# A change to a kernel

A Trainium2 kernel in Tile. Each change is traced through the code before it is run; then its result is given, and at the end why.

## The inputs

From the reference program:

~~~python
D_MODEL = 1024
BATCH = 1
SEQ = 1024
DEPTH = 1
N_MIXERS = 4
GROUP_W = D_MODEL // N_MIXERS
HEAD_DIM = 64
N_HEADS = GROUP_W // HEAD_DIM
S5_GROUP_CH = 16
S5_GROUPS = GROUP_W // S5_GROUP_CH
S5_STATE = 64
RET_CHUNK = 128
ROPE_BASE = 10000.0
RWKV_LORA_W = 64
RWKV_LORA_A = 64
RWKV_LORA_V = 32
RWKV_LORA_G = 128
RWKV_GN_EPS = 64e-5
SB_BLOCK = 128
D_FF = 4 * D_MODEL
NORM_EPS = 1e-6
OFF_S5 = 0
OFF_RET = OFF_S5 + GROUP_W
OFF_SB = OFF_RET + 4 * GROUP_W
OFF_RW = OFF_SB + 3 * GROUP_W
N_RW0 = 3 * GROUP_W + RWKV_LORA_W + RWKV_LORA_A + RWKV_LORA_G
N_IN0 = OFF_RW + N_RW0
N_IN = N_IN0 + RWKV_LORA_V
kernel_name = "hybrid_s5_retnet_rwkv7_stickbreak_trunk"
~~~

The reference program's inputs, by name, type and shape:

~~~text
x: float32 [1, 1024, 1024]
norm_mix_pre: float32 [1, 1024]
norm_mix_post: float32 [1, 1024]
norm_ffn_pre: float32 [1, 1024]
norm_ffn_post: float32 [1, 1024]
w_in_first: float32 [1024, 3072]
w_in_rest: float32 [0, 1024, 3104]
w_out: float32 [1, 1024, 1024]
s5_a_re: float32 [1, 16, 64]
s5_a_im: float32 [1, 16, 64]
s5_log_dt: float32 [1, 16]
s5_b_re: float32 [1, 16, 64, 16]
s5_b_im: float32 [1, 16, 64, 16]
s5_c_re: float32 [1, 16, 16, 64]
s5_c_im: float32 [1, 16, 16, 64]
s5_d: float32 [1, 256]
s5_glu_w1: float32 [1, 256, 256]
s5_glu_w2: float32 [1, 256, 256]
rw_mu: float32 [1, 1024]
rw_vres_mu: float32 [0, 32]
rw_w0: float32 [1, 256]
rw_w2: float32 [1, 64, 256]
rw_a0: float32 [1, 256]
rw_a2: float32 [1, 64, 256]
rw_g2: float32 [1, 128, 256]
rw_v0: float32 [0, 256]
rw_v2: float32 [0, 32, 256]
rw_k_k: float32 [1, 256]
rw_k_a: float32 [1, 256]
rw_r_k: float32 [1, 256]
rw_ln_w: float32 [1, 256]
rw_ln_b: float32 [1, 256]
w_up: float32 [1, 1024, 4096]
w_down: float32 [1, 4096, 1024]
~~~

## The kernel

This version passes the check below. Parts that the changes do not touch are left out, as marked.

~~~python
import math
from collections import deque
from contextlib import ExitStack
import numpy as np
import concourse.bass as bass
import concourse.tile as tile
from concourse import mybir
from concourse._compat import with_exitstack
F32 = mybir.dt.float32
F32R = mybir.dt.float32r
I32 = mybir.dt.int32
BF16 = mybir.dt.bfloat16
AF = mybir.ActivationFunctionType
ALU = mybir.AluOpType
PSUM = bass.MemoryType.PSUM
DRAM = bass.MemoryType.DRAM
S = 1024
D = 1024
DFF = 4096
NK = D // 128
CW = math.exp(-0.5)
L = 64
NCH = S // L
# ... lines 24 to 41 left out
PK = _packs()
PACKS = ("pkc", "pk", "pk2", "pkr", "pks", "pkg")
WIDTH = {k: sum(w for (q, w) in PK.values() if q == k) for k in PACKS}
OFF = {}
# ... lines 46 to 53 left out
class Banks:
    def __init__(self, pool, groups):
        self.pool, self.free = pool, {}
        n = 0
        for k, c in groups.items():
            self.free[k] = deque(range(n, n + c))
            n += c
    def get(self, group, shape, name="ps", hold=False):
        q = self.free[group]
        b = q.popleft()
        if not hold:
            q.append(b)
        ap = self.pool.tile(list(shape), F32, name=f"{name}_b{b}", tag=f"b{b}", bufs=1)
        return (ap, b) if hold else ap
    def back(self, group, b):
        self.free[group].append(b)
    def move(self, a, b, n=None):
        q = self.free.setdefault(b, deque())
        for _ in range(len(self.free[a]) if n is None else n):
            q.append(self.free[a].popleft())
class Arena:
    def __init__(self, pool, prefix, groups):
        self.pool, self.free, self.held = pool, {}, {}
        n = 0
        for k, c in groups.items():
            self.free[k] = deque(f"{prefix}{n + i}" for i in range(c))
            n += c
    def get(self, group, shape, dtype=F32, name="t"):
        tag = self.free[group].popleft()
        ap = self.pool.tile(list(shape), dtype, name=f"{name}_{tag}", tag=tag, bufs=1)
        self.held[id(ap)] = (ap, tag, group)
        return ap
    def put(self, *aps):
        for ap in aps:
            _, tag, group = self.held.pop(id(ap))
            self.free[group].append(tag)
    def move(self, a, b, n=None):
        q = self.free.setdefault(b, deque())
        n = len(self.free[a]) if n is None else n
        for _ in range(n):
            q.append(self.free[a].popleft())
def load_pack(nc, g, I, k, tile):
    nc.sync.dma_start(tile, I[k])
    for n, (o, w) in OFF.items():
        if PK[n][0] == k:
            setattr(g, n, tile[:, o:o + w])
def mm3(nc, ps, ah, al, bh, bl, start, stop, T=None, **k):
    T = T or nc.tensor
    return [T.matmul(ps, ah, bh, start=start, stop=False, **k),
            T.matmul(ps, ah, bl, start=False, stop=False, **k),
            T.matmul(ps, al, bh, start=False, stop=stop, **k)]
class Pace:
    def __init__(self, tc):
        self.tc, self.marks, self.gen, self.n, self.gate = tc, [], None, 0, None
    def mark(self, ins):
        self.marks.append(ins.ins.name)
        return ins
    def behind(self, instrs):
        if self.gate is not None:
            for i in instrs:
                self.tc.add_manual_dep(i.ins, self.gate, mybir.DependencyInfo(
                    mybir.DependencyClass.NoSync, mybir.DependencyReason.DATA), reason="pace")
    def fill(self, n):
        for _ in range(n):
            if next(self.gen, self) is self:
                break
            self.n += 1
def in_turn(tc, instrs):
    for a, b in zip(instrs, instrs[1:]):
        tc.add_manual_dep(b.ins, a.ins.name, mybir.DependencyInfo(
            mybir.DependencyClass.NoSync, mybir.DependencyReason.DATA), reason="turn")
class Traced:
    def __init__(self, t):
        self.t, self.ins = t, None
    def matmul(self, *a, **k):
        self.ins = self.t.matmul(*a, **k)
        return self.ins
    def transpose(self, *a, **k):
        self.ins = self.t.transpose(*a, **k)
        return self.ins
def flat(ap):
    return ap.rearrange("p a b -> p (a b)")
def rstd(nc, pool, ssq, n, eps, tag, r=None, fused=True):
    v = nc.vector
    sh = list(ssq.shape)
    a = pool.tile(sh, F32, name="rn_a", tag=tag + "a")
    v.tensor_scalar(a, ssq, 0.5 / n, 0.5 * eps, ALU.mult, ALU.add)
    r = pool.tile(sh, F32, name="rn_r", tag=tag + "r") if r is None else r
# ... lines 142 to 144 left out
    t = pool.tile(sh, F32, name="rn_t", tag=tag + "t")
# ... lines 146 to 153 left out
def norm_in(tc, g, I, between):
    nc = tc.nc
    V, A, T, P, SY = nc.vector, nc.scalar, nc.tensor, nc.gpsimd, nc.sync
    M = g.M
# ... lines 158 to 160 left out
    def load(a, b):
        for i in range(a, b):
            SY.dma_start(xs[i], I["x"][i * 128:i * 128 + 128, :])
# ... lines 164 to 168 left out
    for i0, n in ((0, 2), (2, 2), (4, 4)):
        for p in range(i0, i0 + n, 2):
            ssq = g.sm.tile([128, 2], F32, name="ssq")
            for q in range(2):
                jk = g.jk.tile([128, D], BF16, name="jk")
                A.activation(jk, xs[p + q], AF.Square, accum_out=ssq[:, q:q + 1])
            if n == 2:
                r = g.sm.tile([128, 2], F32, name="rs")
# ... lines 177 to 198 left out
def weight_tile(tc, g, src, group, shape, hi_eng, lo_eng, spare=False):
    nc = tc.nc
    M = g.M
# ... lines 202 to 213 left out
def proj_ch(tc, g, I, col, sink, w=None, parts=(512, 512)):
    nc = tc.nc
    wh, wl = w or weight_tile(tc, g, I["w_in"][col // 128], "W", [128, NK, 128], *g.we)
    o = 0
    for n in parts:
        t, c = divmod(o, 512)
        if c == 0:
            ps = g.B.get("mm", [128, 512], "mm")
        ts = slice(o, o + n)
        o += n
        for k in range(NK):
            g.pace.behind(mm3(nc, ps[:, c:c + n], wh[:, k], wl[:, k], g.hh[k][:, ts], g.hl[k][:, ts],
                              k == 0, k == NK - 1))
            if k == NK - 1 and o % 512 == 0:
                sink(t, ps)
                if t == 1:
                    g.M.put(wh, wl)
            yield
def proj_tok(tc, g, I, idx, sel, sink):
    nc = tc.nc
    ws = [weight_tile(tc, g, I["w_in2"][idx, h], "W", [128, 4, 256], *g.we, h == 0) for h in range(2)]
    for u0 in range(0, 8, 2):
        ps = g.B.get("mm", [128, 2, 256], "mm")
        for q, u, k in ((q, u, 4 * q + j) for q in range(2) for u in range(2) for j in range(4)):
            wh, wl = ws[q]
            g.pace.behind(mm3(nc, ps[:, u], sel(g.hh[k], u0 + u), sel(g.hl[k], u0 + u), wh[:, k % 4], wl[:, k % 4],
                              u == 0 and k == 0, k == NK - 1, skip_group_check=True))
            if k % 2:
                if u == 1 and k == NK - 1:
                    sink(u0, ps)
                if u0 == 6 and u == 1 and k % 4 == 3:
                    g.M.put(wh, wl)
                yield
def sink_plain(tc, g, dst):
    nc = tc.nc
    def f(t, ps):
        s = g.M2.get("st", [128, 512], F32, "stg")
        nc.scalar.activation(s, ps, AF.Copy)
        nc.sync.dma_start(dst[:, t * 512:(t + 1) * 512], s)
        g.M2.put(s)
    return f
def sink_split(tc, g, dh, dl, eng="A"):
    nc = tc.nc
    def f(t, ps):
        h = g.M2.get("st", [128, 512], F32R, "sth")
        l = g.M2.get("st", [128, 512], F32R, "stl")
        if eng == "A":
            nc.scalar.activation(h, ps, AF.Copy)
        else:
            nc.vector.tensor_copy(h, ps)
        nc.vector.tensor_tensor(l, ps, h.bitcast(F32), ALU.subtract)
        nc.sync.dma_start(dh[:, t * 512:(t + 1) * 512], h.bitcast(F32))
        nc.sync.dma_start(dl[:, t * 512:(t + 1) * 512], l.bitcast(F32))
        g.M2.put(h, l)
    return f
def sink_tok(tc, g, dst):
    nc = tc.nc
    def f(u0, ps):
        s = g.M2.get("st", [128, 2, 256], F32, "stg")
        nc.scalar.activation(s, ps, AF.Copy)
        nc.sync.dma_start(dst[:, u0:u0 + 2, :], s)
        g.M2.put(s)
    return f
def sink_shift(tc, g, a, xs):
    nc = tc.nc
    mu, omu = g.mu[:, a:a + 1], g.omu[:, a:a + 1]
    def f(t, ps):
        o = t * 512
        am = nc.scalar.activation(xs[:, o:o + 512], ps, AF.Copy, scale=omu)
        g.dmark = nc.vector.scalar_tensor_tensor(xs[:, o + 1:o + 512], ps[:, 0:511], mu, xs[:, o + 1:o + 512], ALU.mult, ALU.add)
        g.sunk[a, t] = am.ins, g.dmark.ins
        if t == 0:
            f.last = g.sm.tile([128, 1], F32, name="last", bufs=3)
            nc.scalar.activation(f.last, ps[:, 511:512], AF.Copy, scale=mu)
        else:
            nc.vector.tensor_tensor(xs[:, 512:513], xs[:, 512:513], f.last, ALU.add)
    return f
def rwkv_gates(tc, g, t, m, wa):
    nc = tc.nc
    V, A, T = nc.vector, nc.scalar, nc.tensor
# ... lines 294 to 308 left out
def rwkv_decays(tc, g, sg):
    for q in range(2):
        tc.nc.vector.tensor_tensor_scan(sg[:, q * 256:q * 256 + 256], g.rmask, sg[:, q * 256:q * 256 + 256], 0.0,
                                        ALU.mult, ALU.add)
def rwkv_norms(tc, g, t, m, k_):
    nc = tc.nc
    sq = g.M2.get("e", [128, 512], F32, "e_sq")
    nc.scalar.activation(sq, k_[:, t * 512:t * 512 + 512], AF.Square, scale=g.k_k[:, m:m + 1])
    ps = g.B.get("sp", [128, 512], "ew")
    nc.tensor.matmul(ps, g.bones, sq)
    nc.scalar.activation(sq, ps, AF.Ln, bias=g.tiny)
    return sq
def rwkv_elem(tc, g, t, m, gates, sq, xs):
    nc = tc.nc
    V, A, T, P, SY = nc.vector, nc.scalar, nc.tensor, nc.gpsimd, nc.sync
    M2 = g.M2
    ts = slice(t * 512, t * 512 + 512)
    def c3(x):
        return x.rearrange("p (c t) -> p c t", t=L)
    rr, kk, vv = (x[:, ts] for x in xs)
    sg, aa = gates
    AR, BK = g.AR[m][t], g.BK[m][t]
# ... lines 331 to 334 left out
    A.activation(ip, sg, AF.Exp, scale=CW)
    V.scalar_tensor_tensor(sq, sq, 1e6, kk, ALU.min, ALU.mult)
    k3, p3, i3 = c3(sq), c3(pp), c3(ip)
    V.scalar_tensor_tensor(AR[:, :, 0, 1:L], k3[:, :, 1:L], g.nk_k[:, m:m + 1], p3[:, :, 0:L - 1], ALU.mult, ALU.mult)
# ... lines 339 to 350 left out
def rwkv_bonus(tc, g, t, m, xs):
    nc = tc.nc
    V, T, SY = nc.vector, nc.tensor, nc.sync
    ts = slice(t * 512, t * 512 + 512)
    rr, kk, vv = (x[:, ts] for x in xs)
    V.scalar_tensor_tensor(kk, rr, g.r_k[:, m:m + 1], kk, ALU.mult, ALU.mult)
    ps = g.B.get("sp", [128, 512], "ew")
    T.matmul(ps, g.bones, kk)
    bo = g.M2.get("e", [128, 512], F32, "e_bo")
    V.tensor_tensor(bo, ps, vv, ALU.mult)
    SY.dma_start(g.d_bo[m * 128:(m + 1) * 128, ts], bo)
    g.M2.put(bo)
def rwkv_values(tc, g, t, vs):
    nc = tc.nc
    A, T, P = nc.scalar, nc.tensor, nc.gpsimd
# ... lines 366 to 379 left out
def rwkv_inverse(tc, g, t):
    nc = tc.nc
    V, A, T, P, SY = nc.vector, nc.scalar, nc.tensor, nc.gpsimd, nc.sync
# ... lines 383 to 441 left out
def rwkv_gram(tc, g, c):
    nc = tc.nc
    V, A, T = nc.vector, nc.scalar, nc.tensor
# ... lines 445 to 463 left out
HS = [slice(0, 64), slice(64, 128)]
MH = [(m, h) for m in range(2) for h in range(2)]
def open_bank(T, ps, ops):
    for m, h in MH:
        last = T.matmul(ps[HS[h], m], *ops(m, h), start=m == 0, stop=False, skip_group_check=True)
    return last
def add_bank(T, ps, ops):
    for m, h in MH:
        last = T.matmul(ps[HS[h], m], *ops(m, h), start=False, stop=True, skip_group_check=True)
    return last
def rwkv_values_part(tc, g, c, gram):
    Gr, u, UV = gram[0], c % 2, g.UV[c // 4][:, c % 4]
    ps = g.B.get("rw", [128, 2, 64], "cr")
    open_bank(tc.nc.tensor, ps, lambda m, h: (Gr[h][:, u, m, 0:64], UV[:, m, HS[h]]))
    return ps
def rwkv_chain(tc, g, c, gram, nxt):
    nc = tc.nc
    V, A, T, P = nc.vector, nc.scalar, nc.tensor, nc.gpsimd
# ... lines 482 to 484 left out
    UV, ST = g.UV[c // 4][:, c % 4], g.ST
# ... lines 486 to 488 left out
    rt = g.sm.tile([128, 2, 64], F32, name="rt")
    A.activation(rt, ps, AF.Copy)
    if c < NCH - 1:
        sp = g.sm.tile([128, 2, 64], F32, name="SP")
        P.tensor_tensor(sp, ST, g.PL[:, :, c].unsqueeze(2).to_broadcast([128, 2, 64]), ALU.mult)
    g.pace.gate = g.pace.marks[-1]
    g.pace.fill(g.nf[0])
    ps = g.B.get("rw", [128, 2, 64], "cu")
    for m, h in MH:
# ... lines 498 to 500 left out
    V.tensor_copy(UV[64:128, :, 64:128], ps[64:128])
    g.pace.gate = g.pace.marks[-1]
    g.pace.fill(g.nf[1])
    if c < NCH - 1:
        ps = g.B.get("rw", [128, 2, 64], "cs")
# ... lines 506 to 508 left out
        g.ST = g.sm.tile([128, 2, 64], F32, name="ST", bufs=4)
# ... lines 510 to 518 left out
    A.activation(g.y[:, :, cc * 64:cc * 64 + 64], ps, AF.Copy)
    g.pace.gate = g.pace.marks[-1]
    g.pace.fill(g.nf[2])
def rwkv_out(tc, g, t, yt):
    nc = tc.nc
    V, A, T, P, SY = nc.vector, nc.scalar, nc.tensor, nc.gpsimd, nc.sync
    M = g.M
    ts = slice(t * 512, t * 512 + 512)
    def psw():
        return g.B.get("sp", [128, 512], "ow")
# ... lines 529 to 551 left out
class Stick:
    def __init__(self, tc, g):
        self.tc, self.g = tc, g
        self.kk = [g.M.get("sb", [128, S], F32R, "sbk") for _ in range(4)]
        self.q, self.be, self.wt = {}, {}, {}
        self.queries(0)
        self.vsb = [g.M.get("sb", [128, 4, 256], F32, "vsb") for _ in range(2)]
    def load(self, half):
        g, SY = self.g, self.tc.nc.sync
        cs = slice(512 * half, 512 * half + 512)
        for h in range(4):
            for b in range(2):
                SY.dma_start(self.kk[h][64 * b:64 * b + 64, cs].bitcast(F32), g.d_sk[b, 64 * h:64 * h + 64, cs])
        SY.dma_start(self.vsb[half], g.d_vs[:, 4 * half:4 * half + 4])
    def queries(self, i):
        g, SY = self.g, self.tc.nc.sync
        q = self.q[i] = g.M.get("sb", [128, 8, 128], F32R, "sbq")
        sq = g.d_sq.rearrange("l (h p) t -> p (l h) t", p=64)
        if i:
            for b in range(2):
                SY.dma_start(q[64 * b:64 * b + 64].bitcast(F32), sq[:, :, i * 128:i * 128 + 128])
            return
        for m in range(2):
            for l in range(2):
                for b in range(2):
                    x = slice(4 * l + 2 * m, 4 * l + 2 * m + 2)
                    SY.dma_start(q[64 * b:64 * b + 64, x].bitcast(F32), sq[:, x, 0:128])
    def weights(self, s):
        tc, g = self.tc, self.g
        nc = tc.nc
        V, A, T, SY = nc.vector, nc.scalar, nc.tensor, nc.sync
        M = g.M
        i, h = divmod(s, 4)
        nk = (i + 1) * 128
        q, kk = self.q[i], self.kk[h]
        be = self.be[s] = M.get("sb", [128, S], F32, "be")
        om = M.get("sb", [128, S], F32, "om")
        for b0 in range(0, nk, 512):
            n = min(512, nk - b0)
            z = g.B.get("sz", [128, 512], "z")
            T.matmul(z[:, 0:n], q[:, h], kk[:, b0:b0 + n], start=True, stop=False)
            last = b0 + n == nk
            x = T.matmul(z[:, 0:n], q[:, 4 + h], kk[:, b0:b0 + n], start=False, stop=not last)
            if last:
                x = T.matmul(z[:, n - 128:n], g.identr, g.sbnegr, start=False, stop=True)
            A.activation(om[:, b0:b0 + n], z[:, 0:n], AF.Sigmoid, scale=-0.125)
            A.activation(be[:, b0:b0 + n], z[:, 0:n], AF.Sigmoid, scale=0.125)
        g.pace.mark(x)
        rev = om[:, 0:nk][:, ::-1]
        V.tensor_tensor_scan(rev, rev, rev, 1.0, ALU.mult, ALU.bypass)
        (nc.gpsimd if h == 3 else V).tensor_tensor(be[:, 0:nk - 1], be[:, 0:nk - 1], om[:, 1:nk], ALU.mult)
        M.put(om)
        if h == 3:
            M.put(q)
    def turn(self, s):
        tc, g = self.tc, self.g
        nc = tc.nc
        i = s // 4
        be = self.be.pop(s)
        wt = self.wt[s] = g.M.get("sb", [128, 8, 128], F32, "wt")
        for b0 in range(0, i + 1, 4):
            n = min(4, i + 1 - b0)
            ps = g.B.get("sw", [128, 4, 128], "wtp")
            for u in range(n):
                x = nc.tensor.transpose(ps[:, u], be[:, (b0 + u) * 128:(b0 + u + 1) * 128], g.ident)
            nc.scalar.activation(wt[:, b0:b0 + n], ps[:, 0:n], AF.Copy)
        g.pace.mark(x)
        g.M.put(be)
    def values(self, s):
        tc, g = self.tc, self.g
        nc = tc.nc
        M = g.M
        i, h = divmod(s, 4)
        pr = h // 2
        if pr == 0:
            self.av = g.B.get("sb", [128, 2, 128], "av")
        wts = [self.wt.pop(s - 1), self.wt.pop(s)]
        for kb in range(i + 1):
            for hi in range(2):
                c = 64 * (2 * pr + hi)
                x = nc.tensor.matmul(self.av[64 * hi:64 * hi + 64, pr], self.vsb[kb // 4][:, kb % 4, c:c + 64],
                                     wts[hi][:, kb], start=kb == 0, stop=kb == i)
        g.pace.mark(x)
        M.put(*wts)
        if pr == 1:
            o = M.get("sb", [128, 2, 128], F32, "sbo")
            nc.vector.tensor_copy(o, self.av)
            nc.sync.dma_start(g.d_mx[768:1024, i * 128:i * 128 + 128].rearrange("(r p) t -> p r t", p=128), o)
            M.put(o)
    def done(self):
        self.g.M.put(*self.kk, *self.vsb)
def retention(tc, g, I):
    nc = tc.nc
    V, A, T, P, SY = nc.vector, nc.scalar, g.T, nc.gpsimd, nc.sync
    M, M2 = g.M, g.M2
    G = "rt"
# ... lines 648 to 701 left out
    for n0 in (0, 4):
# ... lines 703 to 718 left out
        for u0 in (0, 2):
            smt = M.get(G, [128, 2, 2, 2, 128], F32, "rsm")
            pss = [g.B.get("rt", [128, 2, 2, 128], "rs") for _ in range(2)]
            for u in range(2):
                ns = slice((n0 + u0 + u) * 128, (n0 + u0 + u) * 128 + 128)
                for m, h in MH:
                    T.matmul(pss[h][:, u, m], k[m][HS[h], ns], q[m][HS[h], ns])
            for h in range(2):
                V.tensor_tensor(smt[:, :, :, h], pss[h], g.dm.rearrange("p (m h i) -> p h m i", m=2, h=2)[:, h]
# ... lines 728 to 776 left out
def cmul(*a, **k):
    for _ in cmul_steps(*a, **k):
        pass
def s5_params(tc, g, I, tp):
    nc = tc.nc
    V, A, T, P, SY = nc.vector, nc.scalar, nc.tensor, nc.gpsimd, nc.sync
    M = g.M
    cnt = [0]
    def tl(n=8, dt=F32):
        cnt[0] += 1
        return tp.tile([128, n], dt, name=f"s5t{cnt[0]}")
    def ts(i0, a, b, o0=ALU.mult, o1=ALU.add):
        o = tl()
        V.tensor_scalar(o, i0, a, b, o0, o1)
        return o
    def tt(a, b, op):
        o = tl()
        V.tensor_tensor(o, a, b, op)
        return o
    def stt(a, s, b, o0, o1):
        o = tl()
        V.scalar_tensor_tensor(o, a, s, b, o0, o1)
        return o
    MAGIC = 12582912.0
    def horner(z, cs):
        t = ts(z, cs[0], None, ALU.mult, ALU.bypass)
        for cc in cs[1:]:
            t = stt(t, cc, z, ALU.add, ALU.mult)
        return t
    def expm1(x):
        x = ts(x, 88.0, -87.0, ALU.min, ALU.max)
        n = ts(x, 1.0 / math.log(2.0), MAGIC, ALU.mult, ALU.add)
        n = ts(n, MAGIC, None, ALU.subtract, ALU.bypass)
# ... lines 810 to 870 left out
    def b3(x, k):
        return x.unsqueeze(2).to_broadcast([128, 8, k])
    def v3(x, k):
        return x[:, 0:8 * k].rearrange("p (t k) -> p t k", k=k)
# ... lines 875 to 881 left out
    pr = tp.tile([128, 8, 9], F32, name="s5pr")
    pi = tp.tile([128, 8, 9], F32, name="s5pi")
# ... lines 884 to 891 left out
    def b4p(x, lo, hi, rev):
        y = x[:, :, lo:hi]
        if rev:
            y = y[:, :, ::-1]
        return y.unsqueeze(3).to_broadcast([128, 8, 8, 16])
    def b4c(x):
        return x.unsqueeze(2).to_broadcast([128, 8, 8, 16])
    def v4(x):
        return x.rearrange("p (t j c) -> p t j c", t=8, j=8)
# ... lines 901 to 945 left out
def s5_main(tc, g, I):
    nc = tc.nc
    V, A, T, P, SY = nc.vector, nc.scalar, g.T, nc.gpsimd, nc.sync
    M, M2 = g.M, g.M2
    G = "s5"
    def psw(sh=(128, 4, 128), name="s5p"):
        return g.B.get("rt", list(sh), name)
    RC, RS = (M.get(G, [128, 8, 128], F32, n) for n in ("RC", "RS"))
# ... lines 954 to 969 left out
    QT = [M.get(G, [128, 8, 128], F32, "QT") for _ in range(2)]
    for ri in range(2):
        SY.dma_start(flat(QT[ri]), g.d_qt[ri])
    def b3(x, k):
        return x.unsqueeze(2).to_broadcast([128, 8, k])
    def v3(x, k):
        return x[:, 0:8 * k].rearrange("p (t k) -> p t k", k=k)
# ... lines 977 to 983 left out
    RH = M.get(G, [128, 8, 128], F32, "RH")
# ... lines 985 to 987 left out
    X = [M.get(G, [128, 8, 128], F32, "s5x") for _ in range(2)]
    for ri in range(2):
        V.memset(X[ri][:, :, 0:1], 0.0)
    for t0 in (0, 4):
        ts = slice(t0, t0 + 4)
        E = []
# ... lines 994 to 1001 left out
        Z = [M2.get("e", [128, 4, 128], F32, "s5z") for _ in range(2)]
# ... lines 1003 to 1022 left out
    CA = [M.get(G, [128, 8, 128], F32, "CA") for _ in range(2)]
    TZ = [M.get(G, [128, 8, 8, 16], F32, "TZ") for _ in range(2)]
# ... lines 1025 to 1088 left out
KO = (4, 5, 2, 3, 0, 1, 6, 7)
def out_weight(tc, g, I, k):
    g.wo[k] = weight_tile(tc, g, I["w_out"][k * 128:(k + 1) * 128, :], "F", [128, D], "A", "V")
def h_half(g):
    g.hf.append([g.M.get("F", [128, 2, 512], F32, "hf") for _ in range(4)])
def out_proj(tc, g, I, i, done):
    nc = tc.nc
    V, A, T, P, SY = nc.vector, nc.scalar, nc.tensor, nc.gpsimd, nc.sync
# ... lines 1097 to 1104 left out
    def part(k):
        q, ks = k // 4, slice(k % 4, k % 4 + 2)
        SY.dma_start(raw[:, k:k + 2], mx[:, k:k + 2, ts])
        P.tensor_scalar(mh[q][:, ks], raw[:, k:k + 2], 1.0, 0.0, ALU.mult, ALU.add)
        P.tensor_tensor(ml[q][:, ks], raw[:, k:k + 2], mh[q][:, ks].bitcast(F32), ALU.subtract)
    for k in KO[0:6:2]:
        part(k)
    def stick_part():
        part(KO[6])
        g.M.put(raw)
    g.sbo.when(i, stick_part)
    ps = [g.B.get("cm", [128, 512], "mmc") for n in range(2)]
    for k in KO:
        assert k < 6 or i in g.sbo.seen
        for n in range(2):
            ns = slice(n * 512, n * 512 + 512)
            mms = mm3(nc, ps[n], mh[k // 4][:, k % 4], ml[k // 4][:, k % 4], g.wo[k][0][:, ns], g.wo[k][1][:, ns],
                      k == KO[0], k == KO[-1])
            g.pace.behind(mms)
# ... lines 1124 to 1127 left out
    ssq = g.sm.tile([128, 2], F32, name="css")
    x1s = []
    for n in range(2):
        jk = g.jk.tile([128, D], BF16, name="jk")
# ... lines 1132 to 1135 left out
    sst = g.sm.tile([128, 1], F32, name="cst")
    V.tensor_tensor(sst, ssq[:, 0:1], ssq[:, 1:2], ALU.add)
    r = rstd(nc, g.sm, sst, D, 1e-6, "c1")
    ssq = g.sm.tile([128, 2], F32, name="css2")
    for n in range(2):
        ns = slice(n * 512, n * 512 + 512)
        x1 = x1s[n]
        V.scalar_tensor_tensor(x1, x1, r, xr[:, ns], ALU.mult, ALU.add)
        SY.dma_start(g.d_x1[ts, ns], x1)
        jk = g.jk.tile([128, D], BF16, name="jk")
        A.activation(jk[:, 0:512], x1, AF.Square, accum_out=ssq[:, n:n + 1])
    g.X.put(xr)
    sst = g.sm.tile([128, 1], F32, name="cst2")
# ... lines 1149 to 1152 left out
def norm2(tc, g, i, x1s, r):
    nc = tc.nc
    V, A, T = nc.vector, nc.scalar, nc.tensor
# ... lines 1156 to 1162 left out
        def copy(n=n, tp=tp):
            for q in range(4):
                k = 4 * n + q
                A.activation(g.hf[i // 4][k // 2][:, k % 2, t4], tp[:, q], AF.Copy, scale=g.g_ffn[:, k:k + 1])
# ... lines 1167 to 1171 left out
    def __init__(self):
        self.seen, self.wait = set(), {}
    def announce(self, i):
        self.seen.add(i)
        self.wait.pop(i, lambda: None)()
    def when(self, i, f):
        if i in self.seen:
            f()
        else:
            self.wait[i] = f
SUB, ADD = ALU.subtract, ALU.add
class Mlp:
    EARLY = 4
    ORDER = (1, 5, 6, 3, 7, 2)
    LEAD = 5
    def __init__(self, tc, g, I, out):
        self.tc, self.g, self.I, self.out = tc, g, I, out
        self.hv, self.raw, self.s1 = {}, {}, {}
    def split(self, src):
        nc = self.tc.nc
        v = self.g.M.get("F", [128, 2, 512], F32R, "v")
        nc.scalar.activation(v[:, 0], src, AF.Copy)
        self.low = nc.vector.tensor_tensor(v[:, 1], src, v[:, 0].bitcast(F32), SUB).ins
        return v
    def tile(self, name):
        return self.g.M2.get("c", [128, 512], F32, name)
    def bank(self):
        return self.g.B.get("up", [128, 512], "pu")
    def tok(self, b, k):
        return self.g.hf[int(b[1]) - 1][2 * (int(b[0]) - 1) + k // 2][:, k % 2]
    def load(self, p):
        g, SY = self.g, self.tc.nc.sync
        r = {}
        for a in range(2):
            w = g.M.get("F", [128, NK, 128], F32, "wraw")
            SY.dma_start(w, self.I["w_up"][2 * p + a])
            for h in range(2):
                r[f"{a + 1}{h + 1}"] = flat(w[:, 4 * h:4 * h + 4])
            r[a] = w
        self.raw[p] = r
    def prod(self, j, src, ps, start):
        nc = self.tc.nc
        v = self.split(src)
        for k in range(4):
            ks, h = slice(k * 128, k * 128 + 128), self.hv[j][k]
            for x, (a, b) in enumerate(((0, 0), (0, 1), (1, 0))):
                nc.tensor.matmul(ps, v[:, a, ks], h[:, b], start=start and k == 0 and x == 0, stop=k == 3 and x == 2,
                                 skip_group_check=True)
        self.g.M.put(v)
    def store(self, p, j, t):
        self.tc.nc.sync.dma_start(self.g.d_f[p][j - 1], t)
    def relu2(self, t, src, p, j=None):
        A = self.tc.nc.scalar
        A.activation(t, src, AF.Relu)
        A.activation(t, t, AF.Square)
        if j:
            self.store(p, j, t)
    def sums(self, p):
        V, r = self.tc.nc.vector, self.raw[p]
        t = self.s1[p] = self.s1t[:, p % 2]
        V.tensor_tensor(t, r["21"], r["22"], ADD)
        V.tensor_tensor(r["21"], r["11"], r["21"], SUB)
        V.tensor_tensor(r["11"], t, r["11"], SUB)
    def finish(self, p, a, b, c, d):
        V = self.tc.nc.vector
        e = self.tile("fs")
        V.tensor_tensor(e, c, d, ADD)
        self.store(p, 5, e)
        V.tensor_tensor(c, a, c, SUB)
        self.store(p, 7, c)
        V.tensor_tensor(a, e, a, SUB)
        self.store(p, 6, a)
        V.tensor_tensor(b, b, a, SUB)
        self.store(p, 3, b)
        self.g.M2.put(a, b, c, d, e)
    def finish_late(self, p):
        g, nc = self.g, self.tc.nc
        V, SY = nc.vector, nc.sync
# ... lines 1250 to 1253 left out
        e = self.tile("fs")
# ... lines 1255 to 1264 left out
    def early(self):
        A = self.tc.nc.scalar
        E = self.EARLY
# ... lines 1268 to 1270 left out
        for j, b in ((1, "11"), (2, "21")):
            self.hv[j] = [self.split(self.tok(b, k)) for k in range(4)]
        self.st = {}
        for p0 in range(0, E + 1, 2):
            x, p1 = {}, {}
            ps = range(p0, min(p0 + 2, E + 1))
            for p in ps:
                if p + 2 <= E:
                    self.load(p + 2)
                x[p], p1[p] = self.bank(), self.tile("p1")
                self.prod(1, self.raw[p]["11"], x[p], True)
                A.activation(p1[p], x[p], AF.Copy)
            for p in ps:
# ... lines 1284 to 1288 left out
                a = self.tile("fa")
# ... lines 1290 to 1292 left out
    def crossed(self):
        nc, g = self.tc.nc, self.g
        V, SY, M = nc.vector, nc.sync, g.M
# ... lines 1296 to 1300 left out
        for k in range(4):
            V.tensor_tensor(t[k], self.tok("12", k), self.tok("11", k), SUB)
            self.hv[5].append(self.split(t[k]))
        low = self.low
# ... lines 1305 to 1312 left out
        for k in range(4):
            V.tensor_tensor(t[k], self.tok("22", k), t[k], SUB)
            self.hv[6].append(self.split(t[k]))
        for p in E:
            y[p] = self.bank()
            self.prod(6, raw[p]["11"], y[p], True)
            u2[p] = self.tile("u2")
# ... lines 1320 to 1322 left out
        for k in range(4):
            with self.tc.issue_after(low):
                V.tensor_tensor(self.tok("12", k), self.tok("22", k), self.tok("12", k), SUB)
            self.hv[7].append(self.split(self.tok("12", k)))
        M.put(*g.hf[1][0:2])
        for p in E:
            self.prod(7, raw[p]["21"], y[p], False)
            u3[p] = self.tile("u3")
# ... lines 1331 to 1335 left out
        for k in range(4):
            V.tensor_tensor(t[k], self.tok("21", k), t[k], SUB)
            self.hv[4].append(self.split(t[k]))
        M.put(*g.hf[0][2:4], *ts)
        for p in E:
            self.prod(4, raw[p]["22"], y[p], False)
            V.tensor_tensor(st[p], y[p], st[p], ADD)
            self.relu2(st[p], st[p], p, 2)
        self.hv[3] = [self.split(self.tok("22", k)) for k in range(4)]
        M.put(*g.hf[1][2:4])
        for p in E:
# ... lines 1347 to 1352 left out
    def pair(self, p, last):
        nc, g = self.tc.nc, self.g
        V, A = nc.vector, nc.scalar
        raw = self.raw[p]
        def prod(j, src, ps, start):
            self.prod(j, src, ps, start)
            if last:
                g.M.put(*self.hv.pop(j))
# ... lines 1361 to 1364 left out
        else:
            x = self.bank()
            p1 = self.tile("p1")
            prod(1, raw["11"], x, True)
            A.activation(p1, x, AF.Copy)
        u2, u3 = self.tile("u2"), self.tile("u3")
# ... lines 1371 to 1373 left out
        if not ahead:
            a = self.tile("fa")
# ... lines 1376 to 1391 left out
        if ahead:
            a = self.tile("fa")
            nc.sync.dma_start(a, g.d_f[p][0])
        self.finish(p, a, p1, u2, u3)
    def up(self):
        E = self.EARLY
        self.crossed()
        for p in range(E, 16):
            if p + 1 < 16:
                self.load(p + 1)
            self.pair(p, p == 15)
            if 0 < p - E <= E:
                self.finish_late(p - E - 1)
    def weights(self, b, p):
        t = self.g.M.get("F", [128, 2, 512], F32, "wd")
        for q in range(2):
            r = (2 * (p + q) + int(b[0]) - 1) * 128
            c = (int(b[1]) - 1) * 512
            self.tc.nc.sync.dma_start(t[:, q], self.I["w_down"][r:r + 128, c:c + 512])
        self.wd.setdefault(b, []).append(t)
    def norm(self, tiles, ss, cs):
        nc, g = self.tc.nc, self.g
        V, SY = nc.vector, nc.sync
        n = len(tiles)
        sst = g.sm.tile([128, n], F32, name="dst")
        V.tensor_tensor(sst, ss[0], ss[1], ADD)
        r = rstd(nc, g.sm, sst, D, 1e-6, f"d{n}", fused=n == 1)
        for x, i in enumerate(tiles):
            for h in range(2):
                ts, ns, o = slice(i * 128, i * 128 + 128), slice(h * 512, h * 512 + 512), cs[x][h]
                V.scalar_tensor_tensor(o, o, r[:, x:x + 1], self.x1[i][:, ns], ALU.mult, ADD)
                SY.dma_start(self.out[ts, ns], o)
    def square(self, src, acc):
        self.tc.nc.scalar.activation(self.g.jk.tile([128, D], BF16, name="jk")[:, 0:512], src, AF.Square,
                                     accum_out=acc)
    def down(self):
        tc, g, I = self.tc, self.g, self.I
# ... lines 1429 to 1433 left out
        def blk(b, p):
            return wd[b][p // 2][:, p % 2]
        def four(group):
            return [g.B.get(group, [128, 512], "pd") for _ in range(4)]
        def sums(name):
            ts = [M.get("F", [128, 2, 512], F32, name) for _ in range(2)]
            return [ts[q // 2][:, q % 2] for q in range(4)], ts
        g.B.move("up", "d0", 4)
        g.B.move("up", "d1", 4)
        ss = {(h, n): g.sm.tile([128, 4], F32, name=f"dss{h}{n}", bufs=1) for h in range(2) for n in range(2)}
# ... lines 1444 to 1447 left out
        def ahead(i):
            if i < len(steps):
                j, p = steps[i]
                if j in need and p % 2 == 0:
                    self.weights(need[j], p)
        def right(j, p):
            a, b, o = into[j]
            V.tensor_tensor(blk(o, p), blk(a, p), blk(b, p), SUB)
        for i in range(self.LEAD):
            ahead(i)
        for i, (j, p) in enumerate(steps):
# ... lines 1459 to 1465 left out
            f = self.tile("fl")
# ... lines 1467 to 1510 left out
        def residual(i):
            self.x1[i] = M.get("F", [128, D], F32, "dx1")
            SY.dma_start(self.x1[i], g.d_x1[i * 128:i * 128 + 128, :])
        def half(c, ps, h, q):
            V.tensor_tensor(c[q], ps, p1[q], ADD)
            self.square(c[q], ss[h, 0][:, q:q + 1])
            if (h, q) == (1, 3):
                o = self.tile("co")
                V.tensor_tensor(o, c[q], gb[:, 0:512], ALU.mult)
                c[q] = o
            else:
                V.tensor_tensor(c[q], c[q], gb[:, 0:512], ALU.mult)
        def last(h, q0, q1, c0, c1):
            qs = slice(q0, q1)
            self.norm(range(4 * h + q0, 4 * h + q1), (ss[h, 0][:, qs], ss[h, 1][:, qs]), list(zip(c0, c1))[qs])
        def mms(ps, v, w, p):
            for x, (a, b) in enumerate(((0, 0), (0, 1), (1, 0))):
                nc.tensor.matmul(ps, v[:, a], w[:, b], start=False, stop=p == 15 and x == 2, skip_group_check=True)
# ... lines 1529 to 1539 left out
            A.activation(v[:, 0], f, AF.Copy)
            V.tensor_tensor(v[:, 1], f, v[:, 0].bitcast(F32), SUB)
            M2.put(f)
            for q in range(2):
                mms(set0[q], v[:, :, q * 128:q * 128 + 128], ws[p], p)
            M2.put(v)
            if p % 4 == 3:
                half(c11, set1[p // 4], 0, p // 4)
        for p in range(16):
            f = M2.get("c", [128, 256], F32, "fl")
            SY.dma_start(f, g.d_f[p][3, :, 256:512])
            if p % 2 == 0:
                vs.append(M.get("F", [128, 2, 2, 256], F32R, "v"))
            v = vs[p // 2][:, p % 2]
            A.activation(v[:, 0], f, AF.Copy)
            V.tensor_tensor(v[:, 1], f, v[:, 0].bitcast(F32), SUB)
            M2.put(f)
            mms(set0[2], v[:, :, 0:128], ws[p], p)
            if p < 4:
                residual(4 + p)
            if p in (3, 5):
                half(p1, set0[p // 4], 1, p // 4)
            if p == 7:
                last(1, 0, 2, p1, c22)
        for p in range(16):
            mms(set0[3], vs[p // 2][:, p % 2, :, 128:256], ws[p], p)
            if p == 2:
                half(p1, set0[2], 1, 2)
                last(1, 2, 3, p1, c22)
            if p == 4:
                last(0, 0, 4, c11, c12)
        half(p1, set0[3], 1, 3)
        last(1, 3, 4, p1, c22)
@with_exitstack
def kernel_body(ctx: ExitStack, tc: tile.TileContext, I, out, dbg=None):
    nc = tc.nc
    V, A, T, P, SY = nc.vector, nc.scalar, nc.tensor, nc.gpsimd, nc.sync
    g = Ctx()
    dr = ctx.enter_context(tc.tile_pool(name="dr", bufs=1, space=DRAM))
    for n, sh, dt in [("d_ret", [768, S], F32), ("d_sq", [2, 256, S], F32), ("d_sk", [2, 256, S], F32),
                      ("d_vs", [128, 8, 256], F32), ("d_vr", [128, 8, 256], F32), ("d_u", [S, 256], F32),
                      ("d_mx", [1024, S], F32), ("d_sg", [128, S], F32), ("d_bo", [256, S], F32),
                      ("d_a", [2, 64, 32, 32], F32), ("d_w", [2, 64, 32, 32], F32), ("d_t", [2, 32, 32, 32], F32),
                      ("d_k", [240, 256], F32), ("d_x1", [S, D], F32), ("d_ca", [2, 128, 1024], F32),
                      ("d_qt", [2, 128, 1024], F32)]:
        setattr(g, n, dr.tile(sh, dt, name=n))
    g.d_f = [dr.tile([7, 128, 512], F32, name=f"d_f{p}") for p in range(16)]
    cp = ctx.enter_context(tc.tile_pool(name="cp", bufs=1))
    g.sm = ctx.enter_context(tc.tile_pool(name="sm", bufs=2))
    g.jk = ctx.enter_context(tc.tile_pool(name="jk", bufs=1))
    m4 = ctx.enter_context(tc.tile_pool(name="m4", bufs=1))
    m2 = ctx.enter_context(tc.tile_pool(name="m2", bufs=1))
    g.B = Banks(ctx.enter_context(tc.tile_pool(name="ps", bufs=1, space=PSUM)), {"mm": 2, "rw": 4, "sp": 2})
    M = g.M = Arena(m4, "s", {"H": 16, "W": 5, "R": 20})
    M2 = g.M2 = Arena(m2, "h", {"st": 4, "e": 10})
    pkc = cp.tile([128, WIDTH["pkc"]], F32, name="pkc")
    load_pack(nc, g, I, "pkc", pkc)
    g.PL = cp.tile([128, 2, NCH], F32, name="PL")
    g.rho = cp.tile([128, 8], F32, name="rho")
    g.rot = cp.tile([128, 7, 2, 8], F32, name="rot")
    g.r2 = cp.tile([128, 8], F32, name="r2")
    der = cp.tile([128, 16], F32, name="der")
    g.omu, g.nk_k, g.ok_a = der[:, 0:8], der[:, 8:10], der[:, 10:12]
    V.tensor_scalar(g.omu, g.mu, -1.0, 1.0, ALU.mult, ALU.add)
    g.tiny, g.gneps, g.eps6 = der[:, 12:13], der[:, 13:14], der[:, 14:15]
    P.memset(g.tiny, 1e-30)
    P.memset(g.gneps, 64e-5)
    P.memset(g.eps6, 1e-6)
    g.pks = M.get("R", [128, WIDTH["pks"]], F32, "pks")
    pre = []
    ln = norm_in(tc, g, I, (lambda: pre.append(weight_tile(tc, g, I["w_in"][22], "W", [128, NK, 128], "A", "V")),
                            lambda: load_pack(nc, g, I, "pks", g.pks)))
    g.B.move("rw", "iv", 2)
    g.B.move("rw", "sp")
    pk = M.get("R", [128, WIDTH["pk"]], F32, "pk")
    load_pack(nc, g, I, "pk", pk)
    pk2 = cp.tile([128, WIDTH["pk2"]], F32, name="pk2")
    load_pack(nc, g, I, "pk2", pk2)
    V.tensor_scalar(g.nk_k, g.k_k, -1.0, None, ALU.mult)
    V.tensor_scalar(g.ok_a, g.k_a, -1.0, 1.0, ALU.mult, ALU.add)
    rr = cp.tile([128, 2, 128], F32R, name="rr")
    V.tensor_copy(rr[:, 0], g.ident)
    V.tensor_copy(rr[:, 1], g.sbneg)
    g.identr, g.sbnegr = rr[:, 0], rr[:, 1]
    g.pace = Pace(tc)
    g.we = "AV"
    g.sunk = {}
    g.nf, g.np = ((1,1,2),(4,46,4,13))
    g.nr = 4
    g.ns = [(2,1)]+[(2,2)]*6+[(2,1)]
    def rw_col(a, side=None, every=8):
        x = M.get("R", [128, S], F32, f"xs{a}")
        first = (pre.pop(), (256, 256, 512)) if pre else ()
        for u, _ in enumerate(proj_ch(tc, g, I, 2048 + 128 * a, sink_shift(tc, g, a, x), *first)):
            if side and u % every == every - 1:
                with tc.issue_after(g.dmark.ins), tc.issue_after(g.pmark):
                    next(side, None)
        return x
    def tok(x, u):
        return x[:, u * 128:u * 128 + 128]
    def proj_rest():
        for j, col in ((0, 256), (1, 384), (2, 512), (3, 640), (4, 1024), (5, 1152)):
            yield from proj_ch(tc, g, I, col, sink_plain(tc, g, g.d_ret[128 * j:128 * j + 128]))
        yield from proj_tok(tc, g, I, 1, tok, sink_tok(tc, g, g.d_vr))
        yield from proj_tok(tc, g, I, 2, tok, sink_tok(tc, g, g.d_u.rearrange("(u p) c -> p u c", p=128)))
        yield from proj_tok(tc, g, I, 0, tok, sink_tok(tc, g, g.d_vs))
        for m in range(2):
            rs = slice(128 * m, 128 * m + 128)
            yield from proj_ch(tc, g, I, 1536 + 128 * m, sink_split(tc, g, g.d_sk[0, rs], g.d_sk[1, rs]))
        gens = []
        for m in range(2):
            rs = slice(128 * m, 128 * m + 128)
            w = weight_tile(tc, g, I["w_in"][10 + m], "W", [128, NK, 128], *("PA"[m], "PV"[m]))
            gens.append(proj_ch(tc, g, I, 1280 + 128 * m, sink_split(tc, g, g.d_sq[0, rs], g.d_sq[1, rs], "V"), w))
            for _ in range(8):
                next(gens[m])
                yield
        for x in gens:
            yield from x
    with tc.tile_pool(name="s5t", bufs=1) as tp:
        sp = s5_params(tc, g, I, tp)
        x2 = [rw_col(6)]
        next(sp)
        x2.append(rw_col(7, sp))
        A.activation(x2[0][0:64], x2[0][0:64], AF.Tanh)
        A.activation(x2[1], x2[1], AF.Sigmoid)
        SY.dma_start(g.d_sg, x2[1])
        M.put(x2[1])
        gates = [rwkv_gates(tc, g, 0, m, x2[0]) for m in range(2)]
        xs = [[None] * 3, [None] * 3]
        rwkv_decays(tc, g, gates[0][0])
        for i in (1, 0, 2):
            xs[0][i] = rw_col(2 * i, sp)
            if i == 1:
                with tc.issue_after(g.sunk[2, 0][1]):
                    rwkv_decays(tc, g, gates[1][0])
        norms = [rwkv_norms(tc, g, 0, 0, xs[0][1])]
    g.X = Arena(ctx.enter_context(tc.tile_pool(name="m5", bufs=1)), "x", {"xr": 1})
    g.AR, g.BK, g.UV, g.Aq = [[], []], [[], []], [], []
    g.pace.gen = proj_rest()
    g.we = "AV"
    def arbk(m):
        g.AR[m].append(M.get("R", [128, 8, 2, L], F32, "AR"))
        g.BK[m].append(M.get("R", [128, 8, 2, L], F32, "BK"))
    xs[1][1] = rw_col(3, sp, 4)
    for _ in sp:
        pass
    norms.append(rwkv_norms(tc, g, 0, 1, xs[1][1]))
    xs[1][0] = rw_col(1)
    arbk(0)
    with tc.issue_after(g.sunk[2, 1][0]):
        rwkv_elem(tc, g, 0, 0, gates[0], norms[0], xs[0])
    xs[1][2] = rw_col(5)
    arbk(1)
    with tc.issue_after(g.sunk[2, 1][0]):
        rwkv_elem(tc, g, 0, 1, gates[1], norms[1], xs[1])
    rwkv_inverse(tc, g, 0)
    with tc.issue_after(g.loop_end):
        rwkv_values(tc, g, 0, (xs[0][2], xs[1][2]))
        for m in range(2):
            rwkv_bonus(tc, g, 0, m, xs[m])
        for m in range(2):
            gates = rwkv_gates(tc, g, 1, m, x2[0])
            rwkv_decays(tc, g, gates[0])
            sq = rwkv_norms(tc, g, 1, m, xs[m][1])
            arbk(m)
            rwkv_elem(tc, g, 1, m, gates, sq, xs[m])
            rwkv_bonus(tc, g, 1, m, xs[m])
            M.put(*xs[m][:2])
        M.put(x2[0])
    for n, k in zip(g.np, (None, 0, 1, 2)):
        g.pace.gate = None if k is None else g.pace.marks[k]
        g.pace.fill(n)
    g.pace.gate = None
    def prepare1():
        g.B.move("sp", "iv", 2)
        rwkv_inverse(tc, g, 1)
        g.B.move("iv", "sp", 2)
        yield
        rwkv_values(tc, g, 1, (xs[0][2], xs[1][2]))
        M.put(xs[0][2], xs[1][2])
    g.B.move("sp", "rw", 2)
    g.B.move("sp", "gy", 2)
    g.B.move("iv", "sp", 2)
    M2.move("e", "g", 6)
    g.ST = g.sm.tile([128, 2, 64], F32, name="ST", bufs=4)
    P.memset(g.ST, 0.0)
    ys = []
    g.we = "AV"
    later = prepare1()
    gram = nxt = rwkv_gram(tc, g, 0)
    g.cr = rwkv_values_part(tc, g, 0, gram)
    for c in range(NCH):
        rwkv_chain(tc, g, c, gram, nxt)
        if c == 6:
            for _ in later:
                pass
        if c % 2 == 0 and c < NCH - 2:
            nxt = rwkv_gram(tc, g, c + 2)
        if c % 2:
            M2.put(*gram[0], gram[1])
            gram = nxt
        next(later, None)
        next(later, None)
        if c % 8 == 7:
            t = c // 8
            ys.append(g.y)
            M.put(g.AR[0][t], g.AR[1][t], g.BK[0][t], g.BK[1][t], g.UV[2 * t], g.UV[2 * t + 1], g.Aq[t])
    for t in range(2):
        rwkv_out(tc, g, t, ys[t])
        g.pace.fill(8)
    M.put(pk)
    M2.move("g", "e")
    M.move("R", "rt", 10)
    M.move("R", "s5")
    g.B.move("rw", "rt")
    g.B.move("gy", "rt")
    g.pace.fill(128 - g.pace.n)
    rt, s5 = retention(tc, g, I), s5_main(tc, g, I)
    g.we = "AV"
    g.T = Traced(T)
    def paced(step):
        g.T.ins = None
        next(step, None)
        if g.T.ins:
            g.pace.mark(g.T.ins)
        g.pace.gate = g.pace.marks[-2]
        g.pace.fill(max(0, min(g.nr, 241 - g.pace.n)))
    for i in range(14):
        paced(rt)
        if g.pace.n >= 164:
            paced(s5)
    for _ in rt:
        pass
    for _ in s5:
        pass
    g.pace.gate = None
    g.pace.fill(241 - g.pace.n)
    M.move("s5", "sb")
    M.move("rt", "sb", 6)
    M.move("rt", "F")
    M.move("W", "F")
    M2.move("e", "cx", 2)
    M2.move("e", "ch")
    g.B.move("sp", "sz")
    g.B.move("rt", "sb", 1)
    g.B.move("rt", "ct", 1)
    g.B.move("rt", "sw")
    sb = Stick(tc, g)
    sb.load(0)
    g.wo = {}
    for k in KO[:2]:
        out_weight(tc, g, I, k)
    g.hf = []
    g.sbo = Ready()
    def out_done(i, x1s, r):
        norm2(tc, g, i, x1s, r)
    def filler():
        yield from proj
        M.put(*g.hh, *g.hl)
        M.move("H", "F")
        M.move("W", "F")
        for k in KO[2:]:
            out_weight(tc, g, I, k)
        M2.move("st", "cx", 2)
        M2.move("st", "c")
        g.gb = [M2.get("c", [128, 512], F32, "gb") for _ in range(2)]
        for n in range(2):
            SY.dma_start(g.gb[n], I["g_post"][n * 512:n * 512 + 512].partition_broadcast(128))
        M.move("F", "cr", 1)
        g.B.move("mm", "cm")
        h_half(g)
        h_half(g)
        for i in range(8):
            yield from out_proj(tc, g, I, i, out_done)
    proj, g.pace.gen = g.pace.gen, filler()
    sb.weights(0)
    sb.weights(1)
    for s in range(32):
        if s == 6:
            sb.load(1)
        if s < 30:
            sb.weights(s + 2)
            if s % 4 == 0 and s < 28:
                sb.queries(s // 4 + 1)
        g.pace.gate = g.pace.marks[-2]
        g.pace.fill(g.ns[s // 4][0])
        sb.turn(s)
        g.pace.gate = g.pace.marks[-2]
        g.pace.fill(g.ns[s // 4][1])
        if s % 2:
            sb.values(s)
        if s % 4 == 3:
            g.sbo.announce(s // 4)
    sb.done()
    g.pace.gate = None
    g.pace.fill(256 + 112 - g.pace.n)
    M.move("sb", "F")
    g.B.move("sb", "up")
    g.B.move("sz", "up")
    g.B.move("sw", "ct")
    g.pace.fill(16)
    for k in KO:
        M.put(*g.wo[k])
    M2.put(*g.gb)
    M2.move("ch", "c")
    M2.move("cx", "c")
    M.move("cr", "F")
    mlp = Mlp(tc, g, I, out)
    mlp.early()
    g.B.move("ct", "up")
    g.B.move("cm", "up")
    mlp.up()
    mlp.down()
    if dbg:
        for n, ap in dbg.items():
            SY.dma_start(ap, getattr(g, n))
def _consts():
    c = {}
    c["ident"] = np.eye(128)
    bo = np.zeros((128, 128))
    bo[:64, :64] = 1
    bo[64:, 64:] = 1
    c["bones"] = bo
    c["cent"] = np.eye(128) - bo / 64
    s, t = np.arange(64)[:, None], np.arange(64)[None, :]
    row = np.concatenate([(t > s) * 1.0, (t >= s) * 1.0], 1)
    c["maskg"] = np.concatenate([row, row], 0)
    rm = np.ones((128, 256))
    rm[:, ::L] = 0
    c["rmask"] = rm
    q, k = np.arange(128)[:, None], np.arange(128)[None, :]
    c["sbneg"] = np.where(k < q, 0.0, -(2.0 ** 100))
    lg = np.log1p(-np.exp2(-5.0 - np.arange(4.0)))
    i = np.arange(128.0)
    rel = i[None, :] - i[:, None]
    c["dm"] = np.concatenate([np.where(rel >= 0, np.exp(lg[h] * np.maximum(rel, 0)), 0) / 8 for h in range(4)], 1)
    c["kdec"] = np.concatenate([np.repeat(np.exp(lg[h] * (127 - i))[:, None] / 8, 64, 1) for h in range(4)], 1)
    qd = np.zeros((128, 2, 128))
    gm = np.zeros((128, 2))
    for m in range(2):
        for h in range(2):
            qd[64 * h:64 * h + 64, m] = np.exp(lg[2 * m + h] * (i + 1))[None, :]
            gm[64 * h:64 * h + 64, m] = np.exp(lg[2 * m + h] * 128)
    c["qdec"], c["gam"] = qd.reshape(128, 256), gm
    inv = np.float32(10000.0) ** (-np.arange(0, 64, 2, dtype=np.float32) / np.float32(64))
    ang = (np.arange(S, dtype=np.float32)[:, None] * inv[None, :].astype(np.float32)).astype(np.float64)
    co, si = np.cos(ang).T, np.sin(ang).T
    c["rope"] = np.stack([np.tile(co, (4, 1)), np.tile(np.concatenate([-si, si], 0), (2, 1))], 1)
    md = np.zeros((128, 16))
    md[112:, :] = np.eye(16)
    c["md"] = md
    return {k: v.astype(np.float32) for k, v in c.items()}
def _arrays(inp):
    i = {k: np.ascontiguousarray(v) for k, v in inp.items()}
    c = _consts()
    def vec(x, n):
        return x.reshape(n, 128).T
    c["g_pre"], c["g_ffn"] = vec(i["norm_mix_pre"][0], 8), vec(i["norm_ffn_pre"][0], 8)
    c["mu"] = vec(i["rw_mu"][0], 8)
    for n in ("w0", "a0", "k_k", "k_a", "r_k", "ln_w", "ln_b"):
        c[n] = vec(i["rw_" + n][0], 2)
    c["w2a2"] = np.concatenate([i["rw_w2"][0], i["rw_a2"][0]], 0)
    c["g2"] = i["rw_g2"][0]
    def gp(x):
        return np.ascontiguousarray(x.reshape(8, 2, 64, -1).transpose(1, 2, 0, 3)).reshape(128, -1)
    c["are"], c["aim"] = gp(i["s5_a_re"][0]), gp(i["s5_a_im"][0])
    c["ldt"] = gp(np.broadcast_to(i["s5_log_dt"][0][:, None], (16, 64)))
    c["bre"], c["bim"] = gp(i["s5_b_re"][0]), gp(i["s5_b_im"][0])
    c["cre"], c["cim"] = gp(i["s5_c_re"][0].transpose(0, 2, 1)), gp(i["s5_c_im"][0].transpose(0, 2, 1))
    c["dsk"] = np.broadcast_to(i["s5_d"][0][None], (128, 256))
    for n, w in (("glu1", "s5_glu_w1"), ("glu2", "s5_glu_w2")):
        c[n] = i[w][0].reshape(2, 128, 256).transpose(1, 0, 2).reshape(128, 512)
    a = {}
    for k in WIDTH:
        a[k] = np.ascontiguousarray(np.concatenate([c[n] for n in OFF if PK[n][0] == k], 1))
    a["rope"] = c["rope"]
    a["x"] = i["x"][0]
    a["w_in"] = np.ascontiguousarray(i["w_in_first"].reshape(8, 128, 24, 128).transpose(2, 1, 0, 3))
# ... lines 1919 to 1925 left out
def kernel(**inputs):
    import concourse.bacc as _bacc
    import concourse.tile as _tile
    from concourse import mybir as _mybir
    from concourse.bass_utils import run_bass_kernel_spmd as _run
    nc = _bacc.Bacc("TRN2", target_bir_lowering=False, num_devices=1)
    arrays, aps = {}, {}
    for n, a in _arrays(inputs).items():
        a = np.ascontiguousarray(a)
        arrays[f"in_{n}_dram"] = a
        aps[n] = nc.dram_tensor(f"in_{n}_dram", a.shape, _mybir.dt.from_np(a.dtype), kind="ExternalInput").ap()
    out = nc.dram_tensor("out_0_dram", (S, D), F32, kind="ExternalOutput").ap()
# ... lines 1938 to 1942 left out
~~~

## The check

Each version is built for the chip and then run in the instruction-level simulator with its race detector on. The run must end, and the outputs must be finite and agree with the reference within bounds. A version can fail by a data race, a semaphore race, a deadlock, NaN or inf, wrong values, a read of memory that it has not written, or a refusal by the build. The simulator fills memory that was never written with NaN and refuses most reads of bytes that still belong to an earlier tile. Tile gives a tile its slot at its first write; tiles of one tag take their slots in the order in which the code first writes them, while other ready work may be reordered; a deadlock over slots is found when the kernel is built.

## Change 1, to the kernel above

~~~diff
--- before.py
+++ after.py
@@ -1642,7 +1642,6 @@
             yield from proj_ch(tc, g, I, col, sink_plain(tc, g, g.d_ret[128 * j:128 * j + 128]))
         yield from proj_tok(tc, g, I, 1, tok, sink_tok(tc, g, g.d_vr))
         yield from proj_tok(tc, g, I, 2, tok, sink_tok(tc, g, g.d_u.rearrange("(u p) c -> p u c", p=128)))
-        yield from proj_tok(tc, g, I, 0, tok, sink_tok(tc, g, g.d_vs))
         for m in range(2):
             rs = slice(128 * m, 128 * m + 128)
             yield from proj_ch(tc, g, I, 1536 + 128 * m, sink_split(tc, g, g.d_sk[0, rs], g.d_sk[1, rs]))
@@ -1656,6 +1655,7 @@
                 yield
         for x in gens:
             yield from x
+        yield from proj_tok(tc, g, I, 0, tok, sink_tok(tc, g, g.d_vs))
     with tc.tile_pool(name="s5t", bufs=1) as tp:
         sp = s5_params(tc, g, I, tp)
         x2 = [rw_col(6)]
@@ -1764,7 +1764,7 @@
         if g.T.ins:
             g.pace.mark(g.T.ins)
         g.pace.gate = g.pace.marks[-2]
-        g.pace.fill(max(0, min(g.nr, 241 - g.pace.n)))
+        g.pace.fill(max(0, min(g.nr, 233 - g.pace.n)))
     for i in range(14):
         paced(rt)
         if g.pace.n >= 164:
@@ -1774,7 +1774,7 @@
     for _ in s5:
         pass
     g.pace.gate = None
-    g.pace.fill(241 - g.pace.n)
+    g.pace.fill(233 - g.pace.n)
     M.move("s5", "sb")
     M.move("rt", "sb", 6)
     M.move("rt", "F")
~~~

### Trace

1. The diff, in order.
   - Hunk 1 removes `proj_tok(..., 0, tok, sink_tok(tc, g, g.d_vs))` from before the `d_sk` projections.
   - Hunk 2 puts it last in `proj_rest`, after `for x in gens: yield from x`. It touches DRAM `d_vs`, arena tags "W" and "st", and banks "mm".
   - Hunk 3 changes the cap in `paced` from 241 to 233.
   - Hunk 4 changes the final `g.pace.fill` before the stick phase from 241 to 233.

2. Steps per generator. `proj_ch` runs two parts of 8 values of k with one `yield` each, so 16. `proj_tok` runs `u0` over 0, 2, 4, 6, each with 16 (q, u, k) trips and a yield on odd k, so 8 per `u0` and 32 in all. The sink is called before the yield at u == 1, k == 7, which is the eighth step of its `u0`.

3. Old positions: `d_ret` 1-96, `d_vr` 97-128, `d_u` 129-160, `d_vs` 161-192, `d_sk` 193-224, first halves of `d_sq` 225-240, second halves 241-256. The total of 256 agrees with the later `256 + 112 - g.pace.n`.

4. New positions: nothing moves through 160. Then `d_sk` is 161-192, first halves of `d_sq` 193-208, second halves 209-224, `d_vs` 225-256. Within `d_vs`, units 0:2 are stored at step 232, 2:4 at 240, 4:6 at 248 and 6:8 at 256.

5. Do retention and S5 lose an input? Retention needs `d_ret` and `d_vr`, complete at 128 and guarded by `g.pace.fill(128 - g.pace.n)`. S5 is started by `paced(s5)` only from n >= 164, past 160. Both positions are unchanged.

6. Does the arena run dry? At 224 both `d_sq` generators have put back their `wh, wl`. Step 225 creates two weight pairs for `proj_tok`, so at 233 four "W" tags are held and one is free. At the old 241 the two `d_sq` generators also held two pairs. `M.move("W", "F")` therefore moves the same number of tags. Some of `weight_tile` is left out, but the held pairs are what its callers put back. "st" needs one tag per `sink_tok` call, put back at once.

7. What n holds at the stick phase: the printed fills give 4+46+4+13 = 67, then 16 chunks of (1,1,2) = 64, making 131, then two `fill(8)`, making 147. `paced` adds up to 4 a call, capped at 233, and `g.pace.fill(233 - g.pace.n)` tops up. The generator is not exhausted, so n is 233 there.

8. Stick inputs at n = 233. `queries(0)` reads `d_sq` columns 0:128, written by step 208. `sb.load(0)` reads `d_sk` columns 0:512, complete by 192. Those close.

9. Is `d_vs` there? `SY.dma_start(self.vsb[half], g.d_vs[:, 4 * half:4 * half + 4])` with half 0 reads units 0, 1, 2, 3. At step 233 only `dst[:, 0:2, :]` has been issued; step 233 is the first step of `u0 = 2`, and its sink comes at 240. Between the fill and `sb.load(0)` stand only arena and bank moves and `Stick(tc, g)`, none of which fills.

10. Could Tile's dependency tracking order the later store first? The load is traced before that store, so the tracked relation is a write after a read: the store at 240 follows the load. No earlier line writes `d_vs`; `sink_tok` on it is the sole printed writer. Units 2 and 3, which are 128 × 2 × 256 fp32, are read from never-written DRAM on every schedule.

11. The second load: at s == 6 `sb.load(1)` comes after fills of 3 for s = 0..3 and 4 for s = 4, 5, totalling 20. n is 253, whereas units 6:8 are stored at 256. It reads two more unwritten units. The old value, 241 + 20 = 261, covered 256.

12. Consequence: `values` with i = 2 uses `self.vsb[0][:, 2]`, so the unwritten contents, NaN in the simulator, would enter `self.av` and then `d_mx`. The unwritten read precedes that NaN.

13. Weighing: no race follows, since Tile orders store after load, and no slot shortage appears. The certain and earliest fault is the half-0 load of `d_vs` units 2:4 before anything writes them, with the half-1 load repeating it. The forecast is a read of unwritten memory, with NaN downstream as the alternative way it could be reported.

Verdict before the run: it reads memory that it has not written, or goes out of bounds (chance of passing: 3 in 100).

### Result

The version produced NaN or inf.

~~~text
NonfiniteError: d_vs_60 has 65536 nan elements, 50%
~~~

## Trying a fix

Step 9 found it. The message's 65536 elements of `d_vs_60` are 128 × 2 × 256, units 2:4, half of what `sb.load(0)` reads. Step 11's load has the same slip. Loading each unit pair after its store cures both and keeps the order and 233.

~~~diff
--- before.py
+++ after.py
@@ -563,5 +563,7 @@
             for b in range(2):
                 SY.dma_start(self.kk[h][64 * b:64 * b + 64, cs].bitcast(F32), g.d_sk[b, 64 * h:64 * h + 64, cs])
-        SY.dma_start(self.vsb[half], g.d_vs[:, 4 * half:4 * half + 4])
+    def load_values(self, u):
+        g, SY = self.g, self.tc.nc.sync
+        SY.dma_start(self.vsb[u // 4][:, u % 4:u % 4 + 2], g.d_vs[:, u:u + 2])
     def queries(self, i):
         g, SY = self.g, self.tc.nc.sync
@@ -1788,4 +1790,5 @@
     sb = Stick(tc, g)
     sb.load(0)
+    sb.load_values(0)
     g.wo = {}
     for k in KO[:2]:
@@ -1817,4 +1820,6 @@
     sb.weights(1)
     for s in range(32):
+        if s in (3, 5, 7):
+            sb.load_values(s - 1)
         if s == 6:
             sb.load(1)
~~~

Stores come at 232, 240, 248 and 256; the loads are traced at n = 233, 242, 249 and 257. Units 2, 4 and 6 are first used at s = 9, 17 and 25, after their loads. No tag or bank is added. The remaining risk is the output projections running eight steps later against the stick phase, with left-out slot uses; their asserts only gain margin, so a pass is likely. Chance of passing: 88 in 100.

The patched version passed the check.

The run confirms that the patched order builds and gives finite, agreeing outputs; the patched version was not run on a chip. It cures the fault: each load of a unit pair is now traced after that pair's store. `proj_tok` for `d_vs` stays last and both fills stay at 233. What it gives up is the two four-unit loads, now four loads of two units. The loads of units 4:6 and 6:8, which mend the second half, were not tested alone.

## Why change 1 failed

The deciding rule comes from the traced program: a load is ordered after a store that is traced before it, and a store traced later can only be made to wait for that load. Before the change, all four `d_vs` stores were traced by step 192, ahead of both loads, so the count at the stick phase did not matter to them. By the code, on a chip the failing load would bring whatever DRAM held into `vsb`.

The trace in hindsight. The forecast of a failure was right and its cause was reached, but the verdict named an unwritten read as the kind, and the run reported NaN. Step 13 allowed for NaN only downstream, whereas the message names `d_vs` itself, the tensor being read. Step 9 decided it, and it holds.

The counts 147, 233 and 253 recount correctly. The second fault, in step 11, was never seen to fail, as the check stopped earlier; the patched version removes it too, by tracing the last two pairs' loads at 249 and 257. Step 6 partly rests on the left-out `weight_tile`; no slot failure came before the NaN report, and none came in the patched version, which keeps the same projection order.

To carry over. When a producer inside a paced generator is moved later, or its fill count lowered, recount the step of each store against the count reached at each consumer outside the generator. A load traced before its store is not repaired by dependency tracking.
